# A change to a kernel

A Trainium2 kernel in raw Bass. Each change is traced through the code before it is run; then its result is given, and at the end why.

## The inputs

From the reference program:

~~~python
D_MODEL = 1024
BATCH = 1
SEQ = 512
DEPTH = 1
CHUNK = 64
Q_BLOCK = 128
MEM_LEN = 256
SB_HEADS = 8
SB_HEAD_DIM = 64
SB_W = SB_HEADS * SB_HEAD_DIM
RET_HEADS = 8
RET_QK_DIM = 64
RET_V_DIM = 128
RET_QK_W = RET_HEADS * RET_QK_DIM
RET_V_W = RET_HEADS * RET_V_DIM
ROPE_BASE = 10000.0
IN_SPLITS = (SB_W, SB_W, SB_W, RET_QK_W, RET_QK_W, RET_V_W, RET_V_W, D_MODEL, D_MODEL)
IN_W = sum(IN_SPLITS)
X_HEADS = 4
X_HEAD_DIM = D_MODEL // X_HEADS
N_EXPERTS = 32
TOP_K = 4
D_FF = D_MODEL
SWIGLU_LIMIT = 7.0
SWIGLU_ALPHA = 1.702
EXPERT_BLOCK = 128
NORM_EPS = 1e-5
kernel_name = "hybrid_stickbreak_retention_xattn_moe"
_drawn_inputs = setup_inputs
def setup_inputs(seed: int = 0) -> dict:
    key = jax.random.key(seed)
    ks = jax.random.split(key, 20)
    f32 = jnp.float32
    def w(k, shape, fan_in):
        return jax.random.normal(k, shape, f32) * fan_in ** -0.5
    def gain(k, shape):
        return 1.0 + 0.02 * jax.random.normal(k, shape, f32)
    L = DEPTH
    return {
        "x": jax.random.normal(ks[0], (BATCH, SEQ, D_MODEL), f32),
        "mem": jax.random.normal(ks[1], (BATCH, MEM_LEN, D_MODEL), f32),
        "g_mix": gain(ks[2], (L, D_MODEL)),
        "w_in": w(ks[3], (L, D_MODEL, IN_W), D_MODEL),
        "w_sb_o": w(ks[4], (L, SB_W, D_MODEL), SB_W),
        "w_ret_o": w(ks[5], (L, RET_V_W, D_MODEL), RET_V_W),
        "w_mix_out": w(ks[6], (L, D_MODEL, D_MODEL), D_MODEL),
        "g_xattn": gain(ks[7], (L, D_MODEL)),
        "g_mem": gain(ks[8], (L, D_MODEL)),
        "w_cq": w(ks[9], (L, D_MODEL, D_MODEL), D_MODEL),
        "w_ckv": w(ks[10], (L, D_MODEL, 2 * D_MODEL), D_MODEL),
        "w_co": w(ks[11], (L, D_MODEL, D_MODEL), D_MODEL),
        "g_moe": gain(ks[12], (L, D_MODEL)),
        "w_router": w(ks[13], (L, D_MODEL, N_EXPERTS), D_MODEL),
        "b_router": 0.01 * jax.random.normal(ks[14], (L, N_EXPERTS), f32),
        "w_exp_in": w(ks[15], (L, N_EXPERTS, D_MODEL, 2 * D_FF), D_MODEL),
        "b_exp_in": 0.01 * jax.random.normal(ks[16], (L, N_EXPERTS, 2 * D_FF), f32),
        "w_exp_out": w(ks[17], (L, N_EXPERTS, D_FF, D_MODEL), D_FF),
        "b_exp_out": 0.01 * jax.random.normal(ks[18], (L, N_EXPERTS, D_MODEL), f32),
        "g_final": gain(ks[19], (D_MODEL,)),
    }
def setup_inputs(seed=0):
    import zlib
    import numpy as np
    out = dict(_drawn_inputs(seed))
    spreads = {}
    factors = {'g_xattn': 3.022,
     'g_mem': 4.384,
     'b_exp_in': 37.054,
     'b_exp_out': 42.805,
     'g_final': 8.027,
     'g_moe': 5.034,
     'b_router': 7.202}
    for name, (base, spread) in spreads.items():
        noise = np.random.default_rng([zlib.crc32(name.encode()), seed]).standard_normal(out[name].shape)
        drawn = base * np.exp(spread * noise) if base else spread * noise
        out[name] = __import__('jax').numpy.asarray(drawn.astype(out[name].dtype))
    for name, factor in factors.items():
        out[name] = (out[name] * factor).astype(out[name].dtype)
    return out
~~~

## The kernel

This version passes the check below. Parts that the changes do not touch are left out, as marked.

~~~python
import itertools
from contextlib import ExitStack
import numpy as np
import concourse.bass as bass
from concourse import mybir
ALU = mybir.AluOpType
ACT = mybir.ActivationFunctionType
F32 = mybir.dt.float32
F32R = mybir.dt.float32r
BF16 = mybir.dt.bfloat16
U32 = mybir.dt.uint32
AX = mybir.AxisListType
P = 128
T = 512
TT = T // P
D = 1024
# ... lines 17 to 22 left out
NE = 32
TOPK = 4
# ... lines 25 to 29 left out
GR = 3
CAP = 32 * GR
SMALL = 10
BIG = NE - SMALL
CYCLE = (3, 3, 2)
CYCLES = (NE - 2) // 3
LOW = 64
LAST_ROW = (BIG - 1) * CAP + (SMALL - 1) * LOW
LATE_ROW = LAST_ROW + LOW
# ... lines 39 to 52 left out
EC = W1 + W2
# ... lines 54 to 86 left out
        self.name, self.kind, self.chunks, self.tiles, self.cols, self.owner = spec
# ... lines 88 to 136 left out
def layer_kernel(nc, x, mem, g_mix, w_in, w_sb_o, w_ret_o, w_mix_out, g_xattn, g_mem, w_cq, w_ckv, w_co,
                 g_moe, w_router, b_router, w_exp_in, b_exp_in, w_exp_out, b_exp_out, g_final,
                 c_mats, c_rot, c_dec, c_tok, out):
    slabs, DENSE, outs_total = lay_slabs()
    assert DENSE % RAW == 0
    DP = 2 * DENSE
# ... lines 143 to 149 stand in the diff
            return ctx.enter_context(nc.sbuf_tensor(name, shape, dt))
        def sem(name):
            return ctx.enter_context(nc.semaphore(name))
        dense = ExitStack()
        def early(name, shape, dt=F32):
            return dense.enter_context(nc.sbuf_tensor(name, shape, dt))
        ident = sb("ident", [P, P])[:, :]
        small = sb("small", [P, 100])
        work = sb("work", [P, 15360])
        ps = ctx.enter_context(nc.psum_tensor("ps", [P, 8, 512], F32))
# ... lines 160 to 169 left out
        ring = sb("ring", [P, EC, CH])
        moe = sb("moe", [P, 8192 + 3 * D])
        bias_f = moe[:, 8192:8192 + 3 * D]
        bias_b = sb("bias_b", [P, 2 * D + D], BF16)
# ... lines 174 to 184 left out
        def w_(a, n):
            return work[:, a:a + n]
# ... lines 187 to 195 left out
        cosine, sine = w_(0, T), w_(T, T)
# ... lines 197 to 200 left out
        res = view(8192, TT, D)
        xs2 = view(0, TT, D)
        q_x, k_x, v_x = view(0, KT, T), view(4096, KT, M), view(6144, MT, D)
        mem_nat = view(12288, MT, D)
# ... lines 205 to 213 left out
        h_nat = view(0, TT, D)
        h_t = view(4096, 4, T)
        g_moe_b = w_(7168, D)
        mats2 = view(12288, 4, P)
        before, ones, iota, exp_rows = (mats2[:, n, :] for n in range(4))
        fill = {3: mats2[:, 0, 0:CAP], 2: mats2[:, 1, 0:LOW]}
        logit = view(12800, TT, NE)
        before_b, ones_b = (w_(15104 + 64 * n, 64).bitcast(BF16) for n in range(2))
        sel_b = w_(15232, 64).bitcast(BF16).rearrange("p (t e) -> p t e", t=TT)
        g_moe_c = small[:, 0:8]
        logit_t = work[:, 6656:7168]
        square = w_(0, 4096).rearrange("p (t n) -> p t n", t=8)
        ss_more = xmax
        at = 12928
        names = {}
        for name, n in (("top", 32), ("topi", 32), ("idxf", 16), ("gate", 16), ("gsum", 4), ("grec", 4), ("nmax", 4),
                        ("rk", 16), ("jj", 16), ("rowf", 16), ("rowi", 16), ("oh", 512), ("sel", 128),
# ... lines 231 to 237 stand in the diff
        w_rt = view(6144, KT, NE)
        top = names["top"].rearrange("p (t n) -> p t n", t=TT)
        topi = names["topi"].bitcast(U32).rearrange("p (t n) -> p t n", t=TT)
        idxf = names["idxf"].rearrange("p (t n) -> p t n", t=TT)
        gate = names["gate"].rearrange("p (t n) -> p t n", t=TT)
        rowi, rowj = names["rowi"].bitcast(U32), names["rowj"].bitcast(U32)
        oh = names["oh"].rearrange("p (t k e) -> p t k e", t=TT, k=TOPK)
        oh2 = moe[:, 1792:2304].rearrange("p (t k e) -> p t k e", t=TT, k=TOPK)
        sel = names["sel"].rearrange("p (t e) -> p t e", t=TT)
        rank = names["rank"].rearrange("p (t e) -> p t e", t=TT)
# ... lines 248 to 254 stand in the diff
        holder = moe[0:1, 2816:2816 + NE * NE].rearrange("p (e f) -> p e f", e=NE)
        place = moe[:, 3840:3840 + NE]
        place_n = moe[:, 3872:3872 + NE]
        order_f = moe[0:1, 3904:3904 + NE]
        OB = (BLK - 1) * NE
        ov_ex, ov_pos, ov_c = (names["oh"][0:1, OB * n:OB * n + OB] for n in range(3))
        ov_tab = names["oh"][0:1, 3 * OB:3 * OB + OVER]
        def m_(a, n):
            return moe[:, a:a + n]
        xrows = moe[0:CAP, 0:D]
        def x_t(g):
            return m_(1024, KT * 32 * g).rearrange("p (k n) -> p k n", k=KT)
        def act_t(g):
            return m_(3328, g * 256).rearrange("p (h j s n) -> p h j s n", h=2, j=g, s=4)
        glu_s = m_(1792, GR * 256).rearrange("p (j a n) -> p j a n", j=GR, a=2)
        act_n = m_(2560, GR * 256).rearrange("p (j a n) -> p j a n", j=GR, a=2)
        y_sb = m_(4096, GR * 256).rearrange("p (j n) -> p j n", j=GR)
        pick = m_(4864, TT * CAP // 2).bitcast(BF16).rearrange("p (t n) -> p t n", t=TT)
        pick_f = m_(4096, TT * CAP).rearrange("p (t n) -> p t n", t=TT)
        tok_b = m_(5056, TT).bitcast(BF16).rearrange("p (t c) -> p t c", t=TT)
        idx = moe[0:CAP, 5060:5061].bitcast(U32)
        sel_now, sel_old, sel_last = (sel_c[0:96, n, :] for n in range(3))
        def held(s):
            if s < FIRST:
                return ring[:, s, :] if s < EC else m_(5120 + CH * (s - EC), CH)
            return w_((4096, 6144, 2048)[s - FIRST], CH)
        pick_l = w_(1536, T).rearrange("p (t h n) -> p t h n", t=TT, h=2)
# ... lines 282 to 290 stand in the diff
        o_sb = view(0, TT, D)
        op_h = oph[:, :].rearrange("p (t n) -> p t n", t=KT)
        op_l = opl[:, :].rearrange("p (t n) -> p t n", t=KT)
        op2_h = op2[:, 0:2048].rearrange("p (t n) -> p t n", t=4)
# ... lines 295 to 299 left out
        w_landed = [sem(f"w_landed{n}") for n in range(RAW)]
        w_ring = [sem(f"w_ring{n}") for n in range(FIRST)] + w_landed[0:SLOTS - FIRST]
        w_hi, w_lo, w_used = sem("w_hi"), sem("w_lo"), sem("w_used")
        in_x = [sem(f"in_x{t}") for t in range(TT)]
        in_mats, in_cols, in_rot, in_mem, in_res = (
            sem(n) for n in ("in_mats", "in_cols", "in_rot", "in_mem", "in_res"))
        in_dec = [sem("in_dec0"), sem("in_dec1")]
        in_gmix, in_neg = sem("in_gmix"), sem("in_neg")
        in_moe, in_bias, in_gfin = sem("in_moe"), sem("in_bias"), sem("in_gfin")
        act_chain, dve_chain = sem("act_chain"), sem("dve_chain")
        tile_done = sem("tile_done")
        tile_out = {"act": sem("tile_out_act"), "dve": sem("tile_out_dve")}
        tr_done, op_hi, op_lo = sem("tr_done"), sem("op_hi"), sem("op_lo")
        z_done, soft_raw, soft_done, zc_done, wexp_done, wts_done, o_done, o_hi, o_lo = (
            sem(n) for n in ("z_done", "soft_raw", "soft_done", "zc_done", "wexp_done", "wts_done", "o_done", "o_hi", "o_lo"))
        ln_done, neg_ready, soft_hi, soft_lo = (sem(n) for n in ("ln_done", "neg_ready", "soft_hi", "soft_lo"))
        rot_done, rot_out = sem("rot_done"), sem("rot_out")
        sc_done, sc_out, ro_done, ro_out = (sem(n) for n in ("sc_done", "sc_out", "ro_done", "ro_out"))
        rs_var, rs_sqrt, y_done = sem("rs_var"), sem("rs_sqrt"), sem("y_done")
        n_sq, n_inv, n_sqrt, n_xs = (sem(n) for n in ("n_sq", "n_inv", "n_sqrt", "n_xs"))
        xs_done, xs_max, xs_exp, xs_prob, xt_done, xt_out, xo_done = (
            sem(n) for n in ("xs_done", "xs_max", "xs_exp", "xs_prob", "xt_done", "xt_out", "xo_done"))
        ht_done, ht_out, lg_half, lgt_done, lgt_out, lg_done, gate_exp, rank_in, rank_done, route_done = (
            sem(n) for n in ("ht_done", "ht_out", "lg_half", "lgt_done", "lgt_out", "lg_done", "gate_exp", "rank_in",
                             "rank_done", "route_done"))
        in_rt, rt_ready, in_fill = sem("in_rt"), sem("rt_ready"), sem("in_fill")
        nat_ready, h_stored, b_one, b_hi, b_lo = (sem(n) for n in ("nat_ready", "h_stored", "b_one", "b_hi", "b_lo"))
        tok_ready, pick_ready, idx_done, idx_out, x_in = (
            sem(n) for n in ("tok_ready", "pick_ready", "idx_done", "idx_out", "x_in"))
        sel_ready, sel_used, xt_made, xt_kept, s_ready, lin_ready, act_ready = (
            sem(n) for n in ("sel_ready", "sel_used", "xt_made", "xt_kept", "s_ready", "lin_ready", "act_ready"))
        bias_turn, at_made, at_kept, y_third, y_kept, y_stored, order_ready = (
            sem(n) for n in ("bias_turn", "at_made", "at_kept", "y_third", "y_kept", "y_stored", "order_ready"))
# ... lines 333 to 339 stand in the diff
        stored = [sem("stored0"), sem("stored1")]
        def dense_source(g):
            for s in slabs.values():
                if s.chunk0 <= g < s.chunk0 + s.chunks:
                    break
            half, name = g - s.chunk0, s.name
            order = list(slabs)
# ... lines 347 to 355 left out
        def expert_chunk(e, c):
            if c < W1:
                return w_exp_in[0, bass.ds(e, 1), c * P:(c + 1) * P, :].rearrange("o p n -> p (o n)")
            q = c - W1
            return w_exp_out[0, bass.ds(e, 1), 2 * P * q:2 * P * q + 2 * P, :].rearrange("o (p a) n -> p (o a n)", a=2)
        UP0 = DP + W1
        UPS, DOWNS = DP + W1 - W2, DP + W1 + EC
        LAST = DP + NE * EC
# ... lines 364 to 369 left out
            def wait(self):
                self.eng.wait_ge(self.s, self.n)
        def pair_out_act(act, p):
            act.wait_ge(o_done, 4 * p + 4)
            nc.scalar.activation(op2_h[:, p, :], ps[:, 6, :], ACT.Copy).then_inc(o_hi, 1)
        def cross_hi(act, hd):
            for dt in range(2):
                act.wait_ge(xo_done, 2 * hd + dt + 1)
                nc.scalar.activation(op_h[:, 2 * hd + dt, :], ps[:, 6 + dt, :], ACT.Copy).then_inc(op_hi, 1)
# ... lines 379 to 398 left out
        def _(sp):
# ... lines 400 to 430 left out
            def refill(e, c, k, turn=0):
                sp.wait_ge(w_used, turn + (DP + k - SLOTS + 1))
# ... lines 433 to 450 left out
            with sp.If(n > 0):
                sp.wait_ge(row_used, (TT - 1) * TOPK)
                with sp.Fori(0, OVER) as j:
                    with sp.If(j < n):
                        b = sp.value_load(table[0:1, bass.ds(j, 1)], min_val=0, max_val=OB - 1)
                        sp.wait_ge(w_used, j * EC + (DP + NE * EC))
# ... lines 457 to 464 left out
        def _(pool):
            pool.dma_start(ident, c_mats[0]).then_inc(in_mats, 16)
# ... lines 467 to 494 left out
            pool.dma_start(mats2, c_mats[4:8].rearrange("c p n -> p c n")).then_inc(in_moe, 16)
# ... lines 496 to 501 left out
            for r in range(3):
                rows = slice(32 * r, 32 * r + 32)
                pool.dma_start(bias_f[rows, 0:2 * D], b_exp_in[0]).then_inc(in_bias, 16)
                pool.dma_start(bias_f[rows, 2 * D:3 * D], b_exp_out[0]).then_inc(in_bias, 16)
            pool.wait_ge(in_bias, 96)
            nc.gpsimd.tensor_scalar(bias_f[0:96, D:2 * D], bias_f[0:96, D:2 * D], 1.0, None, ALU.add).then_inc(b_one, 1)
            pool.wait_ge(in_rt, 32)
            nc.gpsimd.tensor_tensor(w_rt, w_rt, g_moe_c.unsqueeze(2).to_broadcast([P, KT, NE]), ALU.mult).then_inc(rt_ready, 1)
# ... lines 510 to 513 left out
            pool.dma_start(mats2[:, 0:2, :], c_mats[8:10].rearrange("c p n -> p c n")).then_inc(in_fill, 16)
            def gather_rows(g):
                pool.indirect_dma_start(out=xrows[0:32 * g, :], out_offset=None, in_=h_rows,
                                        in_offset=bass.IndirectOffsetOnAxis(ap=idx[0:32 * g, :], axis=0),
                                        bounds_check=T - 1, oob_is_err=False).then_inc(x_in, 16)
            def expert_at(n):
                return pool.value_load(order[0:1, bass.ds(n, 1)], min_val=0, max_val=NE - 1)
            def bias_of(dst, e):
                nc.gpsimd.tensor_copy(dst, exp_rows[0:96, bass.ds(e, 1)].to_broadcast([96, 32])).then_inc(sel_ready, 1)
# ... lines 523 to 531 left out
            pool.wait_ge(idx_out, 1)
# ... lines 533 to 535 left out
            def step(p, old, e, g):
                pool.wait_ge(xt_made, p + 2)
                pool.wait_ge(idx_out, p + 2)
# ... lines 539 to 542 left out
            step(0, 0, 1, CYCLE[0])
            step(1, 1, expert_at(2), CYCLE[1])
            with pool.Fori(0, CYCLES - 1) as m:
                four = [expert_at(m * 3 + (2 + i)) for i in range(4)]
                for i in range(3):
                    step(m * 3 + (2 + i), four[i], four[i + 1], CYCLE[(i + 2) % 3])
            four = [expert_at(NE - 3 + i) for i in range(3)]
            step(NE - 3, four[0], four[1], CYCLE[2])
            pool.wait_ge(sel_used, NE - 1)
            bias_on(four[1], four[2])
            bias_of(sel_last, four[2])
            pool.wait_ge(w_used, DP + up_chunk(NE - 1, W1))
            pool.wait_ge(gl_made, 1)
            pool.wait_ge(y_stored, (NE - 2) * 64)
            def early_row(u):
# ... lines 558 to 576 stand in the diff
                pool.wait_ge(at_made, NE)
                nc.gpsimd.memset(xrows, 0.0).then_inc(zero_ready, 1)
                pool.wait_ge(zero_stored, 16)
                with pool.Fori(0, OVER) as j:
                    with pool.If(j < n):
                        b = pool.value_load(table[0:1, bass.ds(j, 1)], min_val=0, max_val=OB - 1)
                        pool.wait_ge(xt_made, j + NE)
                        pool.wait_ge(idx_out, j + NE)
                        pool.wait_ge(sel_used, j + (NE + 1))
# ... lines 586 to 592 stand in the diff
                        pool.wait_ge(over_used, u - ROWS + 1)
                    pool.indirect_dma_start(out=y_rows[u % ROWS], out_offset=None, in_=y_over,
                                            in_offset=bass.IndirectOffsetOnAxis(ap=rowj[:, u:u + 1], axis=0)
                                            ).then_inc(row_in[u % ROWS], 16)
# ... lines 597 to 603 stand in the diff
            def split(g):
                slot = g % SPL
                c = g // 2
                if g % 2 == 0:
                    act.wait_ge(w_landed[c % RAW], 16 * (c // RAW + 1))
                if g >= SPL:
                    act.wait_ge(w_used, g - SPL + 1)
                nc.scalar.activation(wh[:, slot, :], raw[:, c % RAW, g % 2 * PC:(g % 2 + 1) * PC], ACT.Copy).then_inc(w_hi, 1)
# ... lines 612 to 663 left out
            def fill_out(name, dst, t, nth):
# ... lines 665 to 669 left out
                nc.scalar.activation(dst[:, t, :], ps[:, 7, :], ACT.Copy).then_inc(tile_out["act"], 1)
# ... lines 671 to 712 left out
            for h in range(HEADS):
# ... lines 714 to 717 left out
                for t in range(TT):
                    act.wait_ge(ro_out, 4 * h + t + 1)
                    yv = y_r[:, t, h * P:(h + 1) * P]
                    nc.scalar.activation(yv, yv, ACT.Copy, scale=rs[:, t:t + 1]).then_inc(y_done, 1)
# ... lines 722 to 740 left out
            for k in range(KT):
                act.wait_ge(tile_out["dve"], (slabs["ro0"].out0 if k < 4 else slabs["ro1"].out0 - 4) + k + 1)
                nc.scalar.activation(op_h[:, k, :], m_sb[:, k, :], ACT.Copy).then_inc(op_hi, 1)
# ... lines 744 to 769 left out
            for part in range(3):
                if part:
                    act.wait_ge(b_lo, part)
                nc.scalar.activation(bias_b[0:96 - 32 * part, :], bias_f[0:96 - 32 * part, :], ACT.Copy).then_inc(b_hi, 1)
# ... lines 774 to 780 left out
            def router_tile(k):
# ... lines 782 to 784 left out
                nc.scalar.activation(h_t[:, k % 4, :], ps[:, ROUTER_BANK[k], :], ACT.Copy).then_inc(ht_out, 1)
# ... lines 786 to 802 left out
            nc.scalar.activation(logit_t, ps[:, 4, :], ACT.Copy).then_inc(lgt_out, 1)
# ... lines 804 to 807 left out
            for t in range(TT):
                ins = nc.scalar.activation(gate[:, t, :], top[:, t, 0:TOPK], ACT.Exp, bias=names["nmax"][:, t:t + 1],
# ... lines 810 to 812 left out
            def x_keep(n, g):
                act.wait_ge(xt_made, n + 1)
                nc.scalar.activation(x_t(g).rearrange("p (b k) n -> p b k n", b=2),
                                     ps[:, 6:8, 0:4 * CAP].rearrange("p b (k n) -> p b k n", k=4)[:, :, :, 0:32 * g], ACT.Copy).then_inc(xt_kept, 1)
# ... lines 817 to 819 left out
                    act.wait_ge(act_ready, n)
                nc.scalar.activation(glu_s[:, 0:g], ps[:, 0:g, 0:256].rearrange("p j (n a) -> p j a n", a=2), ACT.Silu,
                                     scale=ALPHA).then_inc(s_ready, 1)
            def act_keep(n, g):
# ... lines 824 to 836 stand in the diff
                for s in range(4):
                    act.dma_start(rows[bass.ds(c, 1), s, :, :, :].rearrange("o t j d -> t (o j) d"),
                                  y_sb[32 * s:32 * s + 32, 0:g, :]).then_inc(y_stored, 16)
            def y_place(n, g, r, down_end, first=False):
                y_evict(n, g, down_end, None if first else n)
                if g > 2:
                    y_send(n, g, y_big, BIG - 1, r)
                else:
                    y_send(n, g, y_small, SMALL - 1, r - BIG)
# ... lines 846 to 850 left out
            x_keep(2, CYCLE[0])
            y_place(0, groups(0), 0, DOWNS, first=True)
            act_keep(1, groups(1))
            def step(p, m, i):
                gate_silu(p, CYCLE[i])
                x_keep(p + 1, CYCLE[(i + 1) % 3])
                y_place(p - 1, CYCLE[i - 1], sorted_place(m, i - 1) if i else m + (BIG - 1), p * EC + (DOWNS - EC))
                act_keep(p, CYCLE[i])
# ... lines 859 to 868 stand in the diff
            x_keep(3, CYCLE[1])
            y_place(1, groups(1), 1, EC + DOWNS)
            act_keep(2, CYCLE[0])
            step(3, 0, 1)
# ... lines 873 to 881 left out
            with act.If(n > 0):
                act.wait_ge(zero_ready, 1)
                act.dma_start(y_over.rearrange("(c p) d -> p c d", p=CAP),
                              xrows.unsqueeze(1).to_broadcast([CAP, NC - NE, D])).then_inc(zero_stored, 16)
                with act.Fori(0, OVER) as j:
                    with act.If(j < n):
                        b = act.value_load(table[0:1, bass.ds(j, 1)], min_val=0, max_val=OB - 1)
# ... lines 889 to 895 stand in the diff
                act.wait_ge(last_used, t + 1)
                nc.scalar.activation(junk, res[:, t, :], ACT.Square,
                                     accum_out=ss[:, t:t + 1]).then_inc(n_sq, 1)
                act.wait_ge(n_inv, 8 + t)
                nc.scalar.activation(rstd[:, t:t + 1], rstd[:, t:t + 1], ACT.Sqrt).then_inc(n_sqrt, 1)
        @block.vector
        def _(dve):
# ... lines 903 to 922 left out
            def norm_scale(xv, dst, tiles, acc, rs, sq_n, inv_n):
                dve.wait_ge(n_sq, sq_n)
                chain(nc.vector.tensor_scalar(rs, acc, 1.0 / D, EPS, ALU.mult, ALU.add))
# ... lines 926 to 1008 left out
            def normed(g):
                bank = ps[:, g % 2, :].rearrange("p (t n) -> p t n", t=TT)
# ... lines 1011 to 1099 left out
            for n in range(2):
# ... lines 1101 to 1104 left out
                if n == 0:
                    for part in range(2):
                        rows = slice(0, 64 - 32 * part)
                        dve.wait_ge(b_hi, part + 1)
                        nc.vector.tensor_tensor(bias_f[rows, :], bias_f[rows, :], bias_b[rows, :], ALU.subtract).then_inc(b_lo, 1)
# ... lines 1110 to 1141 left out
            nc.vector.tensor_copy(sel_b, sel).then_inc(rank_in, 1)
# ... lines 1143 to 1150 left out
            def choose(c, g, table=None):
                table = fill[g] if table is None else table
                nc.vector.tensor_tensor(pick[:, :, 0:32 * g], table.unsqueeze(1).to_broadcast([P, TT, 32 * g]),
                                        slots[:, :, bass.ds(c, 1)].to_broadcast([P, TT, 32 * g]), ALU.is_equal).then_inc(pick_ready, 1)
# ... lines 1155 to 1157 left out
            nc.vector.tensor_tensor(pick_f, fill[GR].unsqueeze(1).to_broadcast([P, TT, CAP]),
                                    slots[:, :, 0:1].to_broadcast([P, TT, CAP]), ALU.is_equal).then_inc(pick_ready, 1)
            nc.vector.tensor_copy(tok_b, names["tokf"].rearrange("p (t c) -> p t c", t=TT)).then_inc(tok_ready, 1)
            choose(1, groups(1))
            def index(n, g):
                dve.wait_ge(idx_done, n)
                nc.vector.tensor_scalar(idx[0:32 * g, :], ps[0:32 * g, 3, 0:1], float(2 * T), None, ALU.add).then_inc(idx_out, 1)
# ... lines 1165 to 1187 left out
            nc.vector.tensor_copy(by_three[:, :, 2:3], order_f[:, BIG:NE].unsqueeze(2)).then_inc(order_ready, 1)
# ... lines 1189 to 1232 left out
            def place_rows():
# ... lines 1234 to 1243 left out
                chain(nc.vector.tensor_scalar(small_, rowf, float((BIG - 1) * CAP), None, ALU.is_ge))
                chain.wait()
                chain(nc.vector.scalar_tensor_tensor(small_, rowf, float(LATE_ROW), small_, ALU.is_lt, ALU.mult))
                chain.wait()
                chain(nc.vector.scalar_tensor_tensor(own, small_, float(LOW - CAP), rk, ALU.mult, ALU.add))
# ... lines 1249 to 1262 left out
                apart, tmp_l = names["apart"], names["tmpl"]
                def set_apart(gates, rows):
                    chain(nc.vector.tensor_tensor(tmp_l, g16, apart, ALU.mult))
                    chain.wait()
                    chain(nc.vector.tensor_tensor(g16, g16, tmp_l, ALU.subtract))
                    chain(nc.vector.tensor_reduce(names[gates], tmp_l.rearrange("p (t k) -> p t k", t=TT), AX.X, ALU.add))
                    chain.wait()
                    chain(nc.vector.tensor_tensor(tmp_l, rowf, apart, ALU.mult))
                    chain.wait()
                    chain(nc.vector.tensor_tensor(rowf, rowf, tmp_l, ALU.subtract))
                    chain(nc.vector.tensor_reduce(names[rows], tmp_l.rearrange("p (t k) -> p t k", t=TT), AX.X, ALU.add))
                    chain.wait()
                for first, gates, rows in ((LATE_ROW, "glate", "rlate"), (LAST_ROW, "glast", "rlast")):
                    chain(nc.vector.tensor_scalar(apart, rowf, float(first), None, ALU.is_ge))
# ... lines 1277 to 1291 stand in the diff
                chain(nc.vector.scalar_tensor_tensor(rowf, names["idxf"], float(CAP), rk, ALU.mult, ALU.add))
                for j in range(2, BLK):
                    chain(nc.vector.scalar_tensor_tensor(jj, rk, float(CAP * j), jj, ALU.is_ge, ALU.add))
                    chain.wait()
                chain(nc.vector.scalar_tensor_tensor(rowf, jj, float(CAP * (NE - 1)), rowf, ALU.mult, ALU.add))
                chain.wait()
                chain(nc.vector.tensor_scalar(rowf, rowf, float(-NE * CAP), 0.0, ALU.add, ALU.max))
                chain.wait()
                chain(nc.vector.tensor_copy(rowj, rowf))
            def overflow():
# ... lines 1302 to 1305 left out
                for j in range(BLK - 1):
                    chain(nc.vector.tensor_scalar(ov_ex[:, j * NE:(j + 1) * NE], cnt[0:1, :], float(CAP * (j + 1)), None, ALU.is_gt))
                chain.wait()
                chain(nc.vector.tensor_tensor_scan(ov_pos, ov_ex, ov_ex, 0.0, ALU.add, ALU.bypass))
                chain(nc.vector.tensor_copy(ov_c[:, 0:P], iota[0:1, 0:P]))
                chain(nc.vector.tensor_scalar(ov_c[:, P:OB], iota[0:1, 0:OB - P], float(P), None, ALU.add))
                chain.wait()
                chain(nc.vector.tensor_tensor(ov_c, ov_c, ov_ex, ALU.mult))
                chain(nc.vector.tensor_scalar(ov_tab, iota[0:1, 0:OVER], 1.0, None, ALU.add))
                chain.wait()
                for a, b in ((0, 9), (9, OVER)):
                    ov_eq = work[0:1, 0:(b - a) * OB].rearrange("p (i c) -> p i c", i=b - a)
                    shape = [1, b - a, OB]
                    chain(nc.vector.tensor_tensor(ov_eq, ov_pos.unsqueeze(1).to_broadcast(shape),
                                                  ov_tab[:, a:b].unsqueeze(2).to_broadcast(shape), ALU.is_equal))
                    chain.wait()
                    chain(nc.vector.tensor_tensor(ov_eq, ov_eq, ov_c.unsqueeze(1).to_broadcast(shape), ALU.mult))
# ... lines 1323 to 1339 left out
            index(2, CYCLE[0])
            choose(expert_at(3), CYCLE[1])
            overflow()
            swiglu(1, groups(1), EC + UPS)
            dve.wait_ge(x_in, 32)
            index(3, CYCLE[1])
            choose(expert_at(4), CYCLE[2])
            place_rows()
            with dve.Fori(0, CYCLES - 1) as m:
                for i in range(3):
                    swiglu(m * 3 + (2 + i), CYCLE[i], m * 3 * EC + ((2 + i) * EC + UPS))
                    dve.wait_ge(x_in, m * 48 + (16 * i + 48))
                    index(m * 3 + (4 + i), CYCLE[(i + 2) % 3])
                    choose(expert_at(m * 3 + (5 + i)), CYCLE[i])
            swiglu(NE - 3, CYCLE[0], (NE - 3) * EC + UPS)
            dve.wait_ge(x_in, (NE - 2) * 16)
            index(NE - 1, CYCLE[2])
            swiglu(NE - 2, CYCLE[1], (NE - 2) * EC + UPS)
            swiglu(NE - 1, CYCLE[2], (NE - 1) * EC + UPS)
            dve.wait_ge(route_done, 2)
            n = dve.value_load(n_over, min_val=0, max_val=OVER)
            def add_row(u):
                t, k = divmod(u, TOPK)
                dve.wait_ge(row_in[u], 16)
                if k:
                    dve.wait_ge(row_used, u)
                nc.vector.scalar_tensor_tensor(res[:, t, :], y_rows[u], gate[:, t, k:k + 1], res[:, t, :],
# ... lines 1367 to 1376 stand in the diff
                with dve.Fori(0, OVER) as j:
                    with dve.If(j < n):
                        b = dve.value_load(table[0:1, bass.ds(j, 1)], min_val=0, max_val=OB - 1)
                        choose(b + NE, GR, iota[:, 0:CAP])
                        dve.wait_ge(x_in, j * 16 + (NE - 1) * 16)
                        index(j + NE, GR)
                        swiglu(j + NE, GR, j * EC + (LAST + W1))
                for u in range(TT * TOPK):
                    dve.wait_ge(row_in[u % ROWS], 16 * (u // ROWS + 2))
                    if u:
                        dve.wait_ge(over_used, u)
                    if u == 0:
                        dve.wait_ge(row_used, (TT - 1) * TOPK)
                    nc.vector.scalar_tensor_tensor(res[:, u // TOPK, :], y_rows[u % ROWS], g2[:, u:u + 1],
                                                   res[:, u // TOPK, :], ALU.mult, ALU.add).then_inc(over_used, 1)
                dve.wait_ge(over_used, TT * TOPK)
            def add_last(t):
                dve.wait_ge(last_done, t + 1)
                if t < TT - 1:
                    dve.wait_ge(row_used, TOPK * (t + 1))
                nc.vector.tensor_tensor(res[:, t, :], ps[:, 2 * t:2 * t + 2, :].rearrange("p a n -> p (a n)"), res[:, t, :],
                                        ALU.add).then_inc(last_used, 1)
            def last_rstd(t):
                dve.wait_ge(n_sq, 19 + t)
                chain(nc.vector.tensor_scalar(rstd[:, t:t + 1], ss[:, t:t + 1], 1.0 / D, EPS, ALU.mult, ALU.add))
                chain.wait()
# ... lines 1403 to 1421 left out
        def _(pe):
# ... lines 1423 to 1502 left out
            def less_soft(u):
                p, kb = UNITS[u]
                pe.wait_ge(soft_lo, u + 1)
                for hh in range(2):
                    for b in range(3, kb - 1, -1):
                        n = T - P * b
                        for part in soft_parts(hh, b):
                            ins = nc.tensor.matmul(ps[:, 2 * (u % RING) + hh, P * (b - kb):P * (b - kb) + n],
                                                   neg_from_r if b == kb else neg_ones_r, part, start=False, stop=True,
                                                   skip_group_check=True)
# ... lines 1513 to 1658 left out
            def index(n, g, first=False):
                pe.wait_ge(pick_ready, n + 1)
                if not first:
                    pe.wait_ge(idx_out, n - 1)
# ... lines 1663 to 1690 left out
            def up(n, g, sel, first=False, over=None):
# ... lines 1692 to 1695 left out
                pe.wait_ge(sel_ready, sel)
                for j in range(g):
                    for s in range(4):
                        ins = nc.tensor.matmul(ps[32 * s:32 * s + 32, j, :], sel_now, b_in[:, s, :, :], start=True, stop=False,
                                               tile_position=(0, 32 * s), skip_group_check=True)
# ... lines 1701 to 1712 left out
            def down(n, g, sel, first=False, over=None):
                pe.wait_ge(at_kept, n + 1)
                if not first:
                    pe.wait_ge(y_kept, n)
                pe.wait_ge(sel_ready, sel)
                for j in range(g):
                    for s in range(4):
                        ins = nc.tensor.matmul(y_bank(s, j), sel_old, b_out[:, s, :], start=(j % 2 == 0), stop=False,
                                               tile_position=(0, 32 * s), skip_group_check=True)
                ins.then_inc(sel_used, 1)
                at = act_t(g)
                for q in range(W2):
                    w = chunk_in(None if over is not None else down_chunk(n, q), over, W1 + q).rearrange("p (a s n) -> p a s n", a=2, s=4)
                    for a in range(2):
                        for j in range(g):
                            for s in range(4):
                                ins = nc.tensor.matmul(y_bank(s, j), at[:, a, j, q, :], w[:, a, s, :], start=False,
                                                       stop=(q == W2 - 1 and a == 1), tile_position=(0, 32 * s),
                                                       skip_group_check=True)
                    ins.then_inc(w_used, 1)
            def last_down():
                pe.wait_ge(at_kept, NE)
                pe.wait_ge(sel_ready, 2 * NE)
                def bank(h, j):
                    return ps[64 * h + 32 * j:64 * h + 32 * j + 32, 7, :]
                for h in range(2):
                    for j in range(2):
                        ins = nc.tensor.matmul(bank(h, j), sel_last, bias_b[0:96, 2 * D + 512 * h:2 * D + 512 * h + 512], start=True,
                                               stop=False, tile_position=(0, 64 * h + 32 * j), skip_group_check=True)
                ins.then_inc(sel_used, 1)
                at = act_t(2)
                for q in range(W2):
                    w = chunk_in(down_chunk(NE - 1, q)).rearrange("p (a h n) -> p a h n", a=2, h=2)
                    for a in range(2):
                        for h in range(2):
                            for j in range(2):
                                ins = nc.tensor.matmul(bank(h, j), at[:, a, j, q, :], w[:, a, h, :], start=False,
                                                       stop=(q == W2 - 1 and a == 1), tile_position=(0, 64 * h + 32 * j),
                                                       skip_group_check=True)
                    ins.then_inc(w_used, 1)
# ... lines 1753 to 1760 stand in the diff
                    rows = slice(64 * h, 64 * h + 64)
                    nc.tensor.matmul(ps[:, 2 * t + h, :], gate_l[rows, t * P:(t + 1) * P], y_last[rows, :],
                                     start=True, stop=False, skip_group_check=True)
            def gated_rows(t, n, rows, stop=False):
                for h in range(2):
                    ins = nc.tensor.matmul(ps[:, 2 * t + h, :], gate_d[n], rows[:, 512 * h:512 * h + 512],
                                           start=False, stop=stop, skip_group_check=True)
                return ins
# ... lines 1769 to 1785 stand in the diff
            for k in range(KT):
                for t in range(TT):
                    ins = nc.tensor.matmul(ps[:, 6 + k // 4, k % 4 * CAP:(k % 4 + 1) * CAP], h_nat[:, t, k * P:(k + 1) * P], pick_f[:, t, :],
                                           start=(t == 0), stop=(t == TT - 1))
# ... lines 1790 to 1794 left out
            index(2, CYCLE[0])
# ... lines 1796 to 1798 left out
            index(3, CYCLE[1])
            down(0, groups(0), 2, first=True)
            act_turn(1, groups(1), 3)
            def step(p, i, to_index=True):
                up(p, CYCLE[i], p * 2 + 1)
                x_turn(p + 1)
                if to_index:
                    index(p + 2, CYCLE[(i + 2) % 3])
                down(p - 1, groups(p - 1), p * 2)
                act_turn(p, CYCLE[i], p + 2)
            for p in range(2, NE - 2):
                step(p, (p - 2) % 3)
            step(NE - 2, 1, to_index=False)
# ... lines 1812 to 1821 stand in the diff
            with pe.If(n > 0):
                with pe.Fori(0, OVER) as j:
                    with pe.If(j < n):
                        index(j + NE, GR)
                        x_turn(j + NE)
                        up(j + NE, GR, j * 2 + (2 * NE + 1), over=j)
                        act_turn(j + NE, GR, j + (NE + 1))
                        down(j + NE, GR, j * 2 + (2 * NE + 2), over=j)
                pe.wait_ge(over_used, TT * TOPK)
# ... lines 1831 to 1846 left out
def kernel(**inputs):
# ... lines 1848 to 1853 left out
    for name, a in given.items():
        arrays[f"in_{name}"] = a
        args.append(nc.dram_tensor(f"in_{name}", a.shape, mybir.dt.from_np(a.dtype), kind="ExternalInput").ap())
# ... lines 1857 to 1860 left out
~~~

## The check

Each version is built for the chip and then run in the instruction-level simulator with its race detector on. The run must end, and the outputs must be finite and agree with the reference within bounds. A version can fail by a data race, a semaphore race, a deadlock, NaN or inf, wrong values, a read of memory that it has not written, or a refusal by the build. The simulator fills memory that was never written with NaN and refuses most reads of bytes that still belong to an earlier tile. The race detector takes semaphore waits and drains, with what follows from them, as order. Queue order serves between TensorE's matmuls and transposes, except in the row-tile case below; on another engine it does not order a compute instruction's write after an earlier compute instruction's read, whatever the distance. It also counts as data races, when nothing orders them, two engines on one PSUM bank and 32-partition quadrant, reads included; two matmuls from different row tiles of one tiling mode into one bank and quadrant; and two Pool instructions in which different Q7 cores both read or both write the same 16 partitions, the cores being counted from each operand's start partition. A wait on an engine's compute instruction covers its earlier compute instructions. Most reads of SBUF or PSUM bytes last written under another tensor's name are refused, padding included.

## Change 1, to the kernel above

~~~diff
--- before.py
+++ after.py
@@ -143,7 +143,6 @@
     h_rows = nc.dram_tensor("h_rows", [T, D], F32, kind="Internal").ap()
     y_main = nc.dram_tensor("y_main", [LAST_ROW, D], F32, kind="Internal").ap()
     y_big, y_small = y_main[0:(BIG - 1) * CAP, :], y_main[(BIG - 1) * CAP:LAST_ROW, :]
-    y_late = nc.dram_tensor("y_late", [CAP, D], F32, kind="Internal").ap()
     y_over = nc.dram_tensor("y_over", [(NC - NE) * CAP, D], F32, kind="Internal").ap()
     with ExitStack() as ctx:
         def sb(name, shape, dt=F32):
@@ -231,7 +230,7 @@
                         ("rank", 128), ("slot", 128), ("cnt", 32), ("slots", TT * NC), ("brt", 32), ("tabi", 32),
                         ("nov", 1), ("tokf", 2 * TT),
                         ("jm", 16), ("gate2", 16), ("rowj", 16), ("key", 32), ("ord", 32), ("base", 32), ("shift", 32),
-                        ("apart", 16), ("glast", 4), ("rlast", 4), ("glate", 4), ("rlate", 4), ("rowl", 4), ("tmpl", 16)):
+                        ("apart", 16), ("glast", 4), ("rlast", 4), ("glate", 4), ("rlate", 4), ("tmpl", 16)):
             names[name] = w_(at, n)
             at += n
         assert at <= 15104
@@ -248,7 +247,6 @@
         slot = names["slot"].rearrange("p (t e) -> p t e", t=TT)
         slots = names["slots"].rearrange("p (t c) -> p t c", t=TT)
         table = names["tabi"][0:1, :].bitcast(U32)
-        rowl = names["rowl"].bitcast(U32)
         order = names["ord"][0:1, :].bitcast(U32)
         n_over = names["nov"][0:1, :].bitcast(U32)
         larger = moe[:, 1792:1792 + NE * NE].rearrange("p (e f) -> p e f", e=NE)
@@ -282,9 +280,10 @@
         gate_l = m_(5120, T)
         y_last = m_(5632, 512)
         junk = m_(0, D)
-        late = [m_(6144, D), m_(9216, D), m_(10240, D), w_(4096, D)]
-        gate_d = [names["oh"][:, P * t:P * t + P] for t in range(TT)] + [
-            mats2[:, 0, :], mats2[:, 1, :], names["sel"], names["rank"]]
+        pick_30 = w_(0, TT * GR * P).rearrange("p (t j s n) -> p t j s n", t=TT, j=GR, s=4)
+        gate_30 = m_(9216, GR * T).rearrange("p (j n) -> p j n", j=GR)
+        y_30 = m_(6144, GR * 256).rearrange("p (j n) -> p j n", j=GR)
+        gate_d = [names["oh"][:, P * k:P * k + P] for k in range(TOPK)]
         y_rows = [w_(0, D), w_(D, D)] + [ring[:, s, D * a:D * a + D] for s in range(6, 12) for a in range(2)] + [
             m_(7168, D), m_(8192, D)]
         g_fin_b = w_(5120, D)
@@ -333,7 +332,6 @@
         row_in = [sem(f"row_in{n}") for n in range(TT * TOPK)]
         row_used, f_last = sem("row_used"), sem("f_last")
         zero_ready, zero_stored, pool_turn, over_used = (sem(n) for n in ("zero_ready", "zero_stored", "pool_turn", "over_used"))
-        late_in = [sem(f"late_in{n}") for n in range(TT)]
         last_used, diag_ready = sem("last_used"), sem("diag_ready")
         zero_x = sem("zero_x")
         pickl_ready, gl_made, gl_kept, last_done = (sem(n) for n in ("pickl_ready", "gl_made", "gl_kept", "last_done"))
@@ -558,19 +556,12 @@
                 pool.indirect_dma_start(out=y_rows[u], out_offset=None, in_=y_main,
                                         in_offset=bass.IndirectOffsetOnAxis(ap=rowi[:, u:u + 1], axis=0)
                                         ).then_inc(row_in[u], 16)
-            def late_row(t):
-                pool.indirect_dma_start(out=late[t], out_offset=None, in_=y_late,
-                                        in_offset=bass.IndirectOffsetOnAxis(ap=rowl[:, t:t + 1], axis=0),
-                                        bounds_check=CAP - 1, oob_is_err=False).then_inc(late_in[t], 16)
             for u in range(FIRST_ROWS):
                 early_row(u)
             pool.wait_ge(at_kept, NE)
             pool.dma_start(g_fin_b, g_final.partition_broadcast(P)).then_inc(in_gfin, 16)
             for u in range(FIRST_ROWS, (TT - 1) * TOPK):
                 early_row(u)
-            pool.wait_ge(y_stored, (NE - 1) * 64)
-            for t in range(TT - 1):
-                late_row(t)
             pool.wait_ge(route_done, 2)
             n = pool.value_load(n_over, min_val=0, max_val=OVER)
             with pool.If(n > 0):
@@ -586,7 +577,7 @@
                         bias_of(sel_now, b % NE)
                         bias_of(sel_old, b % NE)
                         gather_rows(GR)
-                pool.wait_ge(y_stored, n * 64 + (NE - 1) * 64)
+                pool.wait_ge(y_stored, n * 64 + (NE - 2) * 64)
                 pool.sem_inc(pool_turn, 1)
                 for u in range(TT * TOPK):
                     if u >= ROWS:
@@ -597,7 +588,6 @@
                 pool.wait_ge(over_used, TT * TOPK)
             for u in range((TT - 1) * TOPK, TT * TOPK):
                 early_row(u)
-            late_row(TT - 1)
         @block.scalar
         def _(act):
             chain = Chain(act, act_chain)
@@ -824,13 +814,13 @@
                 act.wait_ge(at_made, n + 1)
                 nc.scalar.activation(act_t(g).rearrange("p h j s n -> p h (j s n)"), ps[:, 6:8, 0:g * P], ACT.Copy,
                                      scale=1.0 / ALPHA).then_inc(at_kept, 1)
-            def y_evict(n, g, down_end, stores):
+            def y_evict(n, g, down_end, stores, y=y_sb):
                 act.wait_ge(w_used, down_end)
                 if stores is not None:
                     act.wait_ge(y_stored, stores * 64)
                 if g > 2:
-                    nc.scalar.activation(y_sb[:, 2, :], ps[:, 5, 0:256], ACT.Copy).then_inc(y_third, 1)
-                nc.scalar.activation(y_sb[:, 0:2, :], ps[:, 4, :].rearrange("p (j n) -> p j n", j=2), ACT.Copy).then_inc(y_kept, 1)
+                    nc.scalar.activation(y[:, 2, :], ps[:, 5, 0:256], ACT.Copy).then_inc(y_third, 1)
+                nc.scalar.activation(y[:, 0:2, :], ps[:, 4, :].rearrange("p (j n) -> p j n", j=2), ACT.Copy).then_inc(y_kept, 1)
             def y_send(n, g, dst, tiles, c):
                 act.wait_ge(y_kept, n + 1)
                 rows = dst.rearrange("(c j t) (s d) -> c s t j d", c=tiles, t=32, s=4)
@@ -859,10 +849,11 @@
             def last_step(p):
                 gate_silu(p, CYCLE[2])
                 act.wait_ge(gl_made, 1)
-                nc.scalar.activation(gate_l, ps[:, 6, :], ACT.Copy).then_inc(gl_kept, 1)
-                y_evict(p - 1, CYCLE[1], p * EC + (DOWNS - EC), p - 1)
+                nc.scalar.activation(gate_l, ps[:, 2, :], ACT.Copy).then_inc(gl_kept, 1)
+                nc.scalar.activation(gate_30[:, 0, :], ps[:, 3, :], ACT.Copy).then_inc(gl_kept, 1)
+                nc.scalar.activation(gate_30[:, 1:3, :], ps[:, 6:8, :], ACT.Copy).then_inc(gl_kept, 1)
+                y_evict(p - 1, CYCLE[1], p * EC + (DOWNS - EC), None, y_30)
                 act_keep(p, CYCLE[2])
-                y_send(p - 1, CYCLE[1], y_late, 1, 0)
                 act.wait_ge(w_used, LAST)
                 nc.scalar.activation(y_last, ps[:, 7, :], ACT.Copy).then_inc(y_kept, 1)
             gate_silu(2, CYCLE[0])
@@ -889,7 +880,7 @@
                         x_keep(j + NE, GR)
                         gate_silu(j + NE, GR)
                         act_keep(j + NE, GR)
-                        y_evict(j + NE, GR, j * EC + (LAST + EC), j + (NE - 1))
+                        y_evict(j + NE, GR, j * EC + (LAST + EC), j + (NE - 2))
                         y_send(j + NE, GR, y_over, NC - NE, b)
             act.preload_act_table_set("sqrt_and_others")
             for t in range(TT):
@@ -1277,15 +1268,20 @@
                     chain.wait()
                     set_apart(gates, rows)
                 chain(nc.vector.tensor_copy(rowi, rowf))
-                chain(nc.vector.tensor_scalar(tmp_l[:, 0:TT], names["rlate"], float(LATE_ROW), 8192.0, ALU.is_lt, ALU.mult))
-                chain.wait()
-                chain(nc.vector.scalar_tensor_tensor(rowl, names["rlate"], float(-LATE_ROW), tmp_l[:, 0:TT], ALU.add, ALU.add))
+                chain(nc.vector.tensor_scalar(names["rlate"], names["rlate"], float(-LATE_ROW), None, ALU.add))
                 chain(nc.vector.tensor_scalar(names["rlast"], names["rlast"], float(-LAST_ROW), None, ALU.add))
                 chain.wait()
                 for t in range(TT):
                     chain(nc.vector.tensor_tensor(pick_l[:, t, :, :], iota[:, 0:LOW].unsqueeze(1).to_broadcast([P, 2, LOW]),
                                                   names["rlast"][:, t:t + 1].unsqueeze(2).to_broadcast([P, 2, LOW]), ALU.is_equal))
-                chain.wait()
+                slots_30 = iota[:, 0:CAP].rearrange("p (j n) -> p j n", j=GR).unsqueeze(2).to_broadcast([P, GR, 4, 32])
+                for t in range(TT):
+                    chain(nc.vector.tensor_tensor(pick_30[:, t, :, :, :], slots_30, names["rlate"][:, t:t + 1].unsqueeze(2).unsqueeze(3)
+                                                  .to_broadcast([P, GR, 4, 32]), ALU.is_equal))
+                chain.wait()
+                for t in range(TT):
+                    part = pick_30[:, t, :, :, :].rearrange("p j s n -> p (j s n)")
+                    chain(nc.vector.tensor_scalar(part, part, names["glate"][:, t:t + 1], None, ALU.mult))
                 for t in range(TT):
                     ins = nc.vector.tensor_scalar(pick_l[:, t, :, :], pick_l[:, t, :, :], names["glast"][:, t:t + 1], None, ALU.mult)
                 ins.then_inc(pickl_ready, 1)
@@ -1367,10 +1363,8 @@
                                                ALU.mult, ALU.add).then_inc(row_used, 1)
             def diagonal(n, column):
                 nc.vector.tensor_scalar(gate_d[n], ident, column, None, ALU.mult).then_inc(diag_ready, 1)
-            for t in range(TT):
-                diagonal(t, names["glate"][:, t:t + 1])
             for k in range(TOPK):
-                diagonal(TT + k, gate[:, TT - 1, k:k + 1])
+                diagonal(k, gate[:, TT - 1, k:k + 1])
             for u in range((TT - 1) * TOPK):
                 add_row(u)
             with dve.If(n > 0):
@@ -1753,8 +1747,12 @@
             def gates_turn():
                 pe.wait_ge(pickl_ready, 1)
                 pe.wait_ge(at_kept, NE - 1)
+                pe.wait_ge(idx_out, NE - 1)
                 for t in range(TT):
-                    ins = nc.tensor.transpose(ps[:, 6, t * P:(t + 1) * P], pick_l[:, t, :, :].rearrange("p h n -> p (h n)"), ident)
+                    nc.tensor.transpose(ps[:, 2, t * P:(t + 1) * P], pick_l[:, t, :, :].rearrange("p h n -> p (h n)"), ident)
+                for j, bank in enumerate((3, 6, 7)):
+                    for t in range(TT):
+                        ins = nc.tensor.transpose(ps[:, bank, t * P:(t + 1) * P], pick_30[:, t, j, :, :].rearrange("p s n -> p (s n)"), ident)
                 ins.then_inc(gl_made, 1)
             def own_rows(t):
                 for h in range(2):
@@ -1769,17 +1767,24 @@
             def all_own_rows():
                 for t in range(TT):
                     own_rows(t)
+            def rows_30(t, stop):
+                for j in range(GR):
+                    for s in range(4):
+                        rows = slice(32 * s, 32 * s + 32)
+                        ins = nc.tensor.matmul(ps[:, 2 * t + s // 2, s % 2 * 256:s % 2 * 256 + 256], gate_30[rows, j, t * P:(t + 1) * P],
+                                               y_30[rows, j, :], start=False, stop=stop and j == GR - 1,
+                                               tile_position=(32 * s, 0), skip_group_check=True)
+                return ins
             def last_rows():
-                pe.wait_ge(diag_ready, TT + TOPK)
                 for t in range(TT - 1):
-                    pe.wait_ge(late_in[t], 16)
-                    gated_rows(t, t, late[t], stop=True).then_inc(last_done, 1)
+                    rows_30(t, True).then_inc(last_done, 1)
+                rows_30(TT - 1, False)
+                pe.wait_ge(diag_ready, TOPK)
                 for k in range(TOPK):
                     u = (TT - 1) * TOPK + k
                     pe.wait_ge(row_in[u], 16)
-                    gated_rows(TT - 1, TT + k, y_rows[u])
-                pe.wait_ge(late_in[TT - 1], 16)
-                gated_rows(TT - 1, TT - 1, late[TT - 1], stop=True).then_inc(last_done, 1)
+                    ins = gated_rows(TT - 1, k, y_rows[u], stop=(k == TOPK - 1))
+                ins.then_inc(last_done, 1)
             pe.wait_ge(tok_ready, 1)
             pe.wait_ge(nat_ready, TT)
             pe.wait_ge(pick_ready, 1)
@@ -1812,10 +1817,11 @@
             up(NE - 1, CYCLE[2], 2 * NE - 1)
             gates_turn()
             down(NE - 2, CYCLE[1], 2 * NE - 2)
-            pe.wait_ge(gl_kept, 1)
+            pe.wait_ge(gl_kept, 3)
             act_turn(NE - 1, CYCLE[2], NE)
             last_down()
             pe.wait_ge(y_kept, NE)
+            pe.wait_ge(y_third, BIG)
             all_own_rows()
             pe.wait_ge(route_done, 2)
             n = pe.value_load(n_over, min_val=0, max_val=OVER)
~~~

### Trace

1. The hunks in order.
 - `y_late` and its DRAM bytes go; `rowl` and its 4 columns go.
 - `late` is replaced by `pick_30` (work 0 to 1536), `gate_30` (moe 9216 to 10752) and `y_30` (moe 6144 to 6912); `gate_d` shrinks to four tiles in `oh`.
 - The `late_in` semaphores, `late_row`, and Pool's wait `y_stored, (NE - 1) * 64` go. The overflow waits drop by 64.
 - `y_evict` takes a target. `last_step` copies banks 2, 3, 6 and 7, evicts expert 30 into `y_30`, and no longer sends it.
 - `place_rows` builds `pick_30`; two `diagonal` loops become one.
 - `gates_turn` transposes into banks 2, 3, 6 and 7 after a new wait. `rows_30` is added, `last_rows` uses it, `gl_kept` becomes 3, and `y_third, BIG` is waited for.

2. Sizes. `pick_30` is 4·3·128 = 1536 columns and ends where `pick_l` starts (`w_(1536, T)`). moe has 8192 + 3072 = 11264 columns, so 10752 fits. `gate_30` starts where `y_rows`' `m_(8192, D)` ends. `y_30` lies between `y_last` (ends at 6144) and `m_(7168, D)`. The new names do not collide.

3. Can `pick_30` be overwritten by early rows? `y_rows[0]` and `y_rows[1]` are work 0 to 2048, written by Pool after `pool.wait_ge(gl_made, 1)`. `gl_made` now rises on the last `pick_30` transpose, and a wait on an engine's compute instruction covers its earlier compute instructions. Pool therefore starts after all sixteen transposes, and the overwrite is ordered.

4. Building `pick_30` on DVE. `rlate` is shifted in place and followed by `chain.wait()`; the comparisons are followed by another; then the multiplies by `glate` run on `chain`, followed by the `pick_l` multiplies, the last of which raises `pickl_ready`. PE's `pickl_ready` wait covers the earlier multiplies too. A token with no late row has rlate = 0 - LATE_ROW, which equals no slot, so its row is zero. The earlier `ov_eq` reads at work 0 belong to the same engine and are followed by many `chain.wait()` calls.

5. Banks for `gates_turn`. `up` fills banks 0 to g-1, so bank 2 last held up(30). Its readers are `gate_silu(30)` on ACT and `swiglu(30)` on DVE. PE waits `at_kept, NE - 1` = 31, which is `act_keep(30)`; that follows `gate_silu(30)` on ACT, and act_turn(30) needed `act_ready` from `swiglu(30)`. up(31) has g = 2 and stays in banks 0 and 1. Bank 3 holds index(31), whose DVE reader makes `idx_out` 31, and the new wait asks for NE - 1 = 31. Banks 6 and 7 were read by `x_keep(31)` and `act_keep(30)`, both before `at_kept` 31. All four banks are free.

6. Does `gl_kept` 3 hang anything? ACT in `last_step` does `gate_silu(31)`, waits for `gl_made`, then makes three copies, each raising `gl_kept`. PE runs gates_turn, then down(30), then waits for 3, then act_turn(31). ACT's copies need only `gl_made`. Then `y_evict(30)` needs the end of down(30), and `act_keep(31)` needs act_turn(31). No cycle. While ACT reads banks 2, 3, 6 and 7, PE is in down(30) on the banks `y_evict` reads, 4 and 5; no conflict.

7. Counts. Sends now cover experts 0 to 29, 30·64 = (NE - 2)·64. Overflow eviction j waits (j + NE - 2)·64, and Pool waits n·64 + (NE - 2)·64. `y_kept` still gets 31 from `y_evict(30)` and 32 from `y_last`. `y_third` rises once per three-group expert: two first ones plus 2 per cycle over 10 cycles = 22 = BIG = 32 - 10. The counts agree.

8. Who writes `gate_30` and `y_30` before they are read? ACT's copies and evictions write all 3·512 and 3·256 columns on 128 partitions. PE's waits `y_kept, NE` and `y_third, BIG` cover them. `gate_l` already lies at 5120 in moe and is written earlier; `y_30` comes later on ACT. Whether a ring slot still uses 6144 depends on left-out constants; nothing printed shows a conflict.

9. Indices of `rows_30`. `y_30[32s+n, j, d]` holds slot 32j+n, output columns 256s+d. `gate_30[32s+n, j, t·128+tok]` holds the same slot's gate. The target is bank 2t + s//2, column s%2·256. The sum is the right one, and `start=False` accumulates onto `own_rows`, whose `start=True` matmuls set the bits. In arithmetic it is correct.

10. Do the matmuls of `rows_30` share a bank across row tiles? Take t = 0, j = 0. s = 0 uses rows 0 to 31, `tile_position=(0, 0)`, bank 0, columns 0 to 255. s = 1 uses rows 32 to 63, `tile_position=(32, 0)`, bank 0, columns 256 to 511. s = 2 and s = 3 use rows 64 and 96, both bank 1. Output is all 128 partitions, so every quadrant is shared. The tiling mode is the same: 32 rows by 128 columns. No wait stands between s = 0 and s = 1. The Trainium skill's PSUM page says that different row tiles may not access one bank at the same time, that software must synchronise them, and that disjoint columns still collide. The check counts this as a race and excepts row tiles from TensorE queue order.

11. Comparison with `own_rows`: h = 0 uses rows 0 to 63 into bank 2t, h = 1 rows 64 to 127 into bank 2t+1. Each row tile there has its own bank. `rows_30` puts two in each bank, again for j = 1, 2 and for t = 1 to 3 (banks 2 to 7), and s = 0 of j = 1 also returns to bank 0 after s = 1. For t = 3 the pattern is the same before the diagonal matmuls.

12. The remainder. `diag_ready` reaches TOPK = 4 with four diagonals and is waited for at 4. `last_done` rises three times in the loop and once after it, so `add_last` gets 1 to 4. Neither hangs.

13. Weighing. Waits, counts, layout and buffer reuse trace through. The row-tile sharing in `rows_30` is unconditional, occurring on every run without any schedule dependence, so a data race over PSUM banks is the forecast.

Verdict before the run: it fails with a data race (chance of passing: 5 in 100).

### Result

The version failed with a data race.

~~~text
PsumBankConflict: PSUM bank conflict (core 0): PE WRITE(ps) and the earlier PE WRITE(ps) both use PSUM bank 0, partitions 0-31, and nothing orders them: the earlier instruction is PE instruction #9875 and engine PE is only synchronized with PE instructions through #9866. PSUM collision: two Tensor Engine matmuls from different row tiles (stationary operands at SBUF partitions 0 and 32, tiling mode 32x128) write the same PSUM bank quadrant (partitions 0-127 and 0-127) without ordering. The PE array runs different row tiles of one tiling mode concurrently; on trn2 this is NRT error 1004 (PSUM_COLLISION) at 4 or more fp32 columns per matmul and silently wrong sums at 1-2 columns.
Prior Instruction I-15577 :  PE Matmult out=[dt.float32@ps_set:[[4096, 128], [1, 256]]] in=[dt.float32@moe_set+6144:[[11264, 32], [1, 256]], dt.float32@moe_set+9216:[[11264, 32], [1, 128]]] start_tensor_calc=False stop_tensor_calc=False tile_size=(32, 128) tile_position=(0, 0) 
Current Instruction I-15579 :  PE Matmult out=[dt.float32@ps_set+256:[[4096, 128], [1, 256]]] in=[dt.float32@moe_set+366592:[[11264, 32], [1, 256]], dt.float32@moe_set+369664:[[11264, 32], [1, 128]]] start_tensor_calc=False stop_tensor_calc=False tile_size=(32, 128) tile_position=(32, 0) 
~~~

## Trying a fix

Steps 10 and 11 found this fault. Instructions I-15577 and I-15579 are the s = 0 and s = 1 matmuls of `rows_30`, with tile positions (0, 0) and (32, 0), both in bank 0. A repair must complete even s before odd s, in all eight banks.

~~~diff
--- before.py
+++ after.py
@@ -333,5 +333,5 @@
         row_used, f_last = sem("row_used"), sem("f_last")
         zero_ready, zero_stored, pool_turn, over_used = (sem(n) for n in ("zero_ready", "zero_stored", "pool_turn", "over_used"))
-        last_used, diag_ready = sem("last_used"), sem("diag_ready")
+        last_used, diag_ready, rows_turn = sem("last_used"), sem("diag_ready"), sem("rows_turn")
         zero_x = sem("zero_x")
         pickl_ready, gl_made, gl_kept, last_done = (sem(n) for n in ("pickl_ready", "gl_made", "gl_kept", "last_done"))
@@ -1768,7 +1768,7 @@
                 for t in range(TT):
                     own_rows(t)
-            def rows_30(t, stop):
+            def rows_30(t, odd, stop):
                 for j in range(GR):
-                    for s in range(4):
+                    for s in (odd, odd + 2):
                         rows = slice(32 * s, 32 * s + 32)
                         ins = nc.tensor.matmul(ps[:, 2 * t + s // 2, s % 2 * 256:s % 2 * 256 + 256], gate_30[rows, j, t * P:(t + 1) * P],
@@ -1777,7 +1777,11 @@
                 return ins
             def last_rows():
+                for t in range(TT):
+                    ins = rows_30(t, 0, t < TT - 1)
+                ins.then_inc(rows_turn, 1)
+                pe.wait_ge(rows_turn, 1)
                 for t in range(TT - 1):
-                    rows_30(t, True).then_inc(last_done, 1)
-                rows_30(TT - 1, False)
+                    rows_30(t, 1, True).then_inc(last_done, 1)
+                rows_30(TT - 1, 1, False)
                 pe.wait_ge(diag_ready, TOPK)
                 for k in range(TOPK):
~~~

Within a pass, s and s + 2 write different banks, and each bank sees one 32-row tile. The wait on `rows_turn` covers every even matmul before any odd one starts. The sums keep their columns, and `last_done` still rises four times, after both passes for its t. One semaphore is added where four `late_in` ones went. The main remaining risk is a fault in the later code or in the values, which the race hid. Chance of passing: 88 in 100.

The patched version passed the check.

The run confirms that the row-tile pairing was the fault and the check found no later one; the patched version was not run on a chip. The patch cures it. The cause's "must complete even `s` before odd" is too strong: what is needed is a completion wait or an explicit drain wherever a bank passes from one row tile to another of the same tiling mode, so odd before even, or one wait per `t` with its even strips first, would serve too. The single wait also puts odd strips behind even strips of other banks, which the rule does not ask, and the first `last_done` now follows all even strips.

## Why change 1 failed

The rule that decides is in the check and on the Trainium skill's PSUM page: row tiles of one tiling mode run concurrently, so software must order those that share a bank and quadrant. Before the change the late rows went through `gated_rows`, a diagonal over all 128 rows, so they were not split into row tiles. A chip would be harmed too: at 256 fp32 columns per matmul, the page reports error 1004.

The trace in hindsight. Step 10 decided it by naming the very pair, bank and row tiles that the message prints, and step 11 holds that `own_rows` gives each row tile a bank of its own. Recounted: 4 + 12 = 16 transposes, `y_third` 2 + 20 = 22, 30·64 for the sends, `gate_30` ending at 10752. Step 5's "act_turn(30) needed `act_ready`" and step 6's banks for down(30) rest on left-out lines, as does step 8's doubt about ring slots at 6144, which it marked. The patched version keeps those buffers, waits and counts and passes, so the check finds no fault in them.

To carry over. When a full-height matmul is split into row strips with `tile_position`, list the PSUM bank and output quadrants of each strip: two strips from different row tiles of one tiling mode that share a bank and a quadrant need a completion wait or an explicit drain between them, even for disjoint columns.
